# Modulation-weight loads moved from the sync queue to the GpSimd queue, with a new issue schedule and separate landing semaphores

A Trainium2 kernel in raw Bass, reviewed for correctness before it was run.

## The reference

~~~python
import jax, jax.numpy as jnp
from jax import lax
import numpy as np
D_MODEL = 1024
BATCH = 1
SEQ = 256
DEPTH = 2
DEC_BATCH = 1
DEC_SEQ = 256
PAST_LEN = 128
GRID_W = 64
Q_BLOCK = 128
ROPE_THETA = 10000.0
EPS = 1e-6
N_HEADS_A = 8
N_KV_HEADS_A = 2
HEAD_DIM_A = 64
N_HEADS_B = 8
QK_NOPE_DIM = 64
QK_ROPE_DIM = 32
V_DIM_B = 64
Q_LORA = 256
KV_LORA = 128
WIDTH_A = N_HEADS_A * HEAD_DIM_A
WIDTH_B = N_HEADS_B * V_DIM_B
D_MIX = WIDTH_A + WIDTH_B
KV_WIDTH_A = N_KV_HEADS_A * HEAD_DIM_A
D_IN = WIDTH_A + 2 * KV_WIDTH_A + Q_LORA + KV_LORA + QK_ROPE_DIM
D_FF = 2816
CONV_W = 3
N_MOD = 6
kernel_name = "hybrid_gqa_mla_convffn_encoder"
def rms_norm(x, g):
    xf = x.astype(jnp.float32)
    y = xf * lax.rsqrt(jnp.mean(xf * xf, axis=-1, keepdims=True) + EPS)
    return (y * g.astype(jnp.float32)).astype(x.dtype)
def axial_rope_tables(n_tokens, rot_dim):
    rows = n_tokens // GRID_W
    row = jnp.repeat(jnp.arange(rows, dtype=jnp.float32), GRID_W)
    col = jnp.tile(jnp.arange(GRID_W, dtype=jnp.float32), rows)
    quarter = rot_dim // 4
    inv_freq = ROPE_THETA ** (-jnp.arange(quarter, dtype=jnp.float32) / quarter)
    ang = jnp.stack([row, col], axis=-1)[:, :, None] * inv_freq
    return jnp.cos(ang), jnp.sin(ang)
def apply_axial_rope(x, cos, sin):
    d = x.shape[-1]
    q = d // 4
    s_len = x.shape[1]
    bshape = (1, s_len) + (1,) * (x.ndim - 3) + (2, q)
    c = cos.reshape(bshape)
    s = sin.reshape(bshape)
    xr = x.astype(jnp.float32).reshape(x.shape[:-1] + (2, 2, q))
    x1 = xr[..., 0, :]
    x2 = xr[..., 1, :]
    out = jnp.stack([x1 * c - x2 * s, x2 * c + x1 * s], axis=-2)
    return out.reshape(x.shape).astype(x.dtype)
def block_attention(q, k, v):
    b, s, hk, g, dk = q.shape
    dv = v.shape[-1]
    nb = s // Q_BLOCK
    scale = dk ** -0.5
    kf = k.astype(jnp.float32)
    vf = v.astype(jnp.float32)
    qb = q.astype(jnp.float32).reshape(b, nb, Q_BLOCK, hk, g, dk).transpose(1, 0, 2, 3, 4, 5)
    def one_block(qi):
        sc = jnp.einsum('bqhgd,bkhd->bhgqk', qi, kf) * scale
        p = jax.nn.softmax(sc, axis=-1)
        return jnp.einsum('bhgqk,bkhd->bqhgd', p, vf)
    o = lax.map(one_block, qb)
    return o.transpose(1, 0, 2, 3, 4, 5).reshape(b, s, hk, g, dv).astype(q.dtype)
def depthwise_conv_centred(u, w, bias):
    up = jnp.pad(u, ((0, 0), (1, 1), (0, 0)))
    s = u.shape[1]
    return up[:, 0:s] * w[0] + up[:, 1:s + 1] * w[1] + up[:, 2:s + 2] * w[2] + bias
def encoder_layer(x, mod, cos_a, sin_a, cos_b, sin_b, g_attn, w_in, g_q_a, g_k_a, g_cq, w_uq,
                  g_ckv, w_ukv, g_out_a, g_out_b, w_o, g_ffn, w_up, conv_w, conv_b, w_down):
    b, s, _ = x.shape
    shift_a, scale_a, gate_a, shift_f, scale_f, gate_f = jnp.split(mod[:, None, :], N_MOD, axis=-1)
    h = rms_norm(x, g_attn) * (1.0 + scale_a) + shift_a
    proj = h @ w_in
    idx = np.cumsum([WIDTH_A, KV_WIDTH_A, KV_WIDTH_A, Q_LORA, KV_LORA])
    q_a, k_a, v_a, c_q, c_kv, k_r = jnp.split(proj, [int(i) for i in idx], axis=-1)
    q_a = q_a.reshape(b, s, N_KV_HEADS_A, N_HEADS_A // N_KV_HEADS_A, HEAD_DIM_A)
    k_a = k_a.reshape(b, s, N_KV_HEADS_A, HEAD_DIM_A)
    v_a = v_a.reshape(b, s, N_KV_HEADS_A, HEAD_DIM_A)
    q_a = apply_axial_rope(rms_norm(q_a, g_q_a), cos_a, sin_a)
    k_a = apply_axial_rope(rms_norm(k_a, g_k_a), cos_a, sin_a)
    o_a = block_attention(q_a, k_a, v_a).reshape(b, s, WIDTH_A)
    q_b = (rms_norm(c_q, g_cq) @ w_uq).reshape(b, s, N_HEADS_B, QK_NOPE_DIM + QK_ROPE_DIM)
    q_nope, q_rope = jnp.split(q_b, [QK_NOPE_DIM], axis=-1)
    q_rope = apply_axial_rope(q_rope, cos_b, sin_b)
    kv = (rms_norm(c_kv, g_ckv) @ w_ukv).reshape(b, s, N_HEADS_B, QK_NOPE_DIM + V_DIM_B)
    k_nope, v_b = jnp.split(kv, [QK_NOPE_DIM], axis=-1)
    k_rope = apply_axial_rope(k_r, cos_b, sin_b)
    k_rope = jnp.broadcast_to(k_rope[:, :, None, :], (b, s, N_HEADS_B, QK_ROPE_DIM))
    q_full = jnp.concatenate([q_nope, q_rope], axis=-1)[:, :, :, None, :]
    k_full = jnp.concatenate([k_nope, k_rope], axis=-1)
    o_b = block_attention(q_full, k_full, v_b).reshape(b, s, WIDTH_B)
    o = jnp.concatenate([rms_norm(o_a, g_out_a), rms_norm(o_b, g_out_b)], axis=-1) @ w_o
    x = x + gate_a * o
    h = rms_norm(x, g_ffn) * (1.0 + scale_f) + shift_f
    u = depthwise_conv_centred(h @ w_up, conv_w, conv_b)
    val, gate = jnp.split(u, 2, axis=-1)
    y = (jax.nn.silu(gate) * val) @ w_down
    return x + gate_f * y
def encode(x, c, w_ada, b_ada, g_attn, w_in, g_q_a, g_k_a, g_cq, w_uq, g_ckv, w_ukv,
           g_out_a, g_out_b, w_o, g_ffn, w_up, conv_w, conv_b, w_down, g_final):
    n_tokens = x.shape[1]
    cos_a, sin_a = axial_rope_tables(n_tokens, HEAD_DIM_A)
    cos_b, sin_b = axial_rope_tables(n_tokens, QK_ROPE_DIM)
    c_act = jax.nn.silu(c)
    for l in range(DEPTH):
        mod = c_act @ w_ada[l] + b_ada[l]
        x = encoder_layer(x, mod, cos_a, sin_a, cos_b, sin_b, g_attn[l], w_in[l], g_q_a[l], g_k_a[l],
                          g_cq[l], w_uq[l], g_ckv[l], w_ukv[l], g_out_a[l], g_out_b[l], w_o[l],
                          g_ffn[l], w_up[l], conv_w[l], conv_b[l], w_down[l])
    return rms_norm(x, g_final)
def setup_inputs(seed: int = 0) -> dict:
    key = jax.random.key(seed)
    ks = jax.random.split(key, 24)
    f32 = jnp.float32
    def nrm(k, shape, scale):
        return jax.random.normal(k, shape, f32) * scale
    def gain(k, shape):
        return 1.0 + 0.02 * jax.random.normal(k, shape, f32)
    return {
        "x_prompt": nrm(ks[0], (BATCH, SEQ, D_MODEL), 1.0),
        "x_sample": nrm(ks[1], (DEC_BATCH, DEC_SEQ, D_MODEL), 1.0),
        "c_prompt": nrm(ks[2], (BATCH, D_MODEL), 1.0),
        "c_sample": nrm(ks[3], (DEC_BATCH, D_MODEL), 1.0),
        "w_ada": nrm(ks[4], (DEPTH, D_MODEL, N_MOD * D_MODEL), 0.02),
        "b_ada": nrm(ks[5], (DEPTH, N_MOD * D_MODEL), 0.01),
        "g_attn": gain(ks[6], (DEPTH, D_MODEL)),
        "w_in": nrm(ks[7], (DEPTH, D_MODEL, D_IN), D_MODEL ** -0.5),
        "g_q_a": gain(ks[8], (DEPTH, HEAD_DIM_A)),
        "g_k_a": gain(ks[9], (DEPTH, HEAD_DIM_A)),
        "g_cq": gain(ks[10], (DEPTH, Q_LORA)),
        "w_uq": nrm(ks[11], (DEPTH, Q_LORA, N_HEADS_B * (QK_NOPE_DIM + QK_ROPE_DIM)), Q_LORA ** -0.5),
        "g_ckv": gain(ks[12], (DEPTH, KV_LORA)),
        "w_ukv": nrm(ks[13], (DEPTH, KV_LORA, N_HEADS_B * (QK_NOPE_DIM + V_DIM_B)), KV_LORA ** -0.5),
        "g_out_a": gain(ks[14], (DEPTH, WIDTH_A)),
        "g_out_b": gain(ks[15], (DEPTH, WIDTH_B)),
        "w_o": nrm(ks[16], (DEPTH, D_MIX, D_MODEL), D_MIX ** -0.5),
        "g_ffn": gain(ks[17], (DEPTH, D_MODEL)),
        "w_up": nrm(ks[18], (DEPTH, D_MODEL, 2 * D_FF), D_MODEL ** -0.5),
        "conv_w": nrm(ks[19], (DEPTH, CONV_W, 2 * D_FF), CONV_W ** -0.5),
        "conv_b": nrm(ks[20], (DEPTH, 2 * D_FF), 0.01),
        "w_down": nrm(ks[21], (DEPTH, D_FF, D_MODEL), D_FF ** -0.5),
        "g_final": gain(ks[22], (D_MODEL,)),
    }
def reference(x_prompt, x_sample, c_prompt, c_sample, w_ada, b_ada, g_attn, w_in, g_q_a, g_k_a,
              g_cq, w_uq, g_ckv, w_ukv, g_out_a, g_out_b, w_o, g_ffn, w_up, conv_w, conv_b,
              w_down, g_final):
    y_prompt = encode(x_prompt, c_prompt, w_ada, b_ada, g_attn, w_in, g_q_a, g_k_a, g_cq, w_uq,
                      g_ckv, w_ukv, g_out_a, g_out_b, w_o, g_ffn, w_up, conv_w, conv_b, w_down,
                      g_final)
    y_sample = encode(x_sample, c_sample, w_ada, b_ada, g_attn, w_in, g_q_a, g_k_a, g_cq, w_uq,
                      g_ckv, w_ukv, g_out_a, g_out_b, w_o, g_ffn, w_up, conv_w, conv_b, w_down,
                      g_final)
    return (y_prompt, y_sample)
_drawn_inputs = setup_inputs
def setup_inputs(seed=0):
    import zlib
    import numpy as np
    out = dict(_drawn_inputs(seed))
    spreads = {}
    factors = {'g_attn': 8.0,
     'g_q_a': 8.0,
     'g_k_a': 8.0,
     'g_cq': 8.0,
     'g_ckv': 6.842,
     'g_out_a': 7.082,
     'g_out_b': 7.209,
     'g_ffn': 5.532,
     'conv_b': 8.0,
     'g_final': 2.821}
    for name, (base, spread) in spreads.items():
        noise = np.random.default_rng([zlib.crc32(name.encode()), seed]).standard_normal(out[name].shape)
        drawn = base * np.exp(spread * noise) if base else spread * noise
        out[name] = __import__('jax').numpy.asarray(drawn.astype(out[name].dtype))
    for name, factor in factors.items():
        out[name] = (out[name] * factor).astype(out[name].dtype)
    return out
~~~

## The kernel before

This version passed the check below.

Parts that the change does not touch are left out, as marked.

~~~python
from contextlib import ExitStack
import concourse.bass as bass
import numpy as np
from concourse import mybir
F32 = mybir.dt.float32
F32R = mybir.dt.float32r
ALU = mybir.AluOpType
ACT = mybir.ActivationFunctionType
AX_X = mybir.AxisListType.X
P = 128
D_MODEL = 1024
DEPTH = 2
SEQ = 256
NSEQ = 2
T = NSEQ * SEQ
TT = T // P
KD = D_MODEL // P
GRID_W = 64
THETA = 10000.0
EPS = 1e-6
HEADS = 8
HD = 64
KV_HEADS = 2
NOPE = 64
ROT = 32
QK_B = NOPE + ROT
Q_LORA = 256
KV_LORA = 128
D_FF = 2816
FT = D_FF // P
N_MOD = 6
C_CQ = 0
C_CKV = C_CQ + Q_LORA
C_KR = C_CKV + KV_LORA
C_Q = C_KR + ROT
C_K = C_Q + HEADS * HD
C_V = C_K + KV_HEADS * HD
D_IN = C_V + KV_HEADS * HD
CHUNKS = [(C_CQ, 256), (C_CKV, 160), (C_Q, 256), (C_Q + 256, 256), (C_K, 256)]
SLOT = 1024
RING = 4
GROUPS = [8, 8, 6]
S_IN = 0
S_UQ = S_IN + 2 * len(CHUNKS)
S_UKV = S_UQ + 4
S_WO = S_UKV + 2
S_FFN = S_WO + KD
S_UP, S_DOWN = [], []
# ... lines 49 to 53 left out
SLOTS = _at
ROUNDS = SLOTS // RING
assert SLOTS % RING == 0 and sum(GROUPS) == FT
PC_GATTN = 0
PC_GFFN = PC_GATTN + KD
PC_GOUT = PC_GFFN + KD
PC_GCQ = PC_GOUT + KD
PC_GCKV = PC_GCQ + 2
PC_BADA = PC_GCKV + 1
PC_CW = PC_BADA + N_MOD * KD
PC_CB = PC_CW + 3 * 2 * FT
NPC = PC_CB + 2 * FT
SHIFT_A, SCALE_A, GATE_A, SHIFT_F, SCALE_F, GATE_F = range(N_MOD)
UNITS = [("a", s, p + 4 * g, g == 0) for s in range(NSEQ) for p in range(4) for g in range(2)]
UNITS += [("b", s, h, True) for s in range(NSEQ) for h in range(HEADS)]
NU = len(UNITS)
QK_BLOCKS = [(0, 0, 4), (0, 4, 4), (1, 8, 2)]
ORDER = [(0, SCALE_A), (0, GATE_A), (0, SHIFT_F), (0, SCALE_F), (0, GATE_F),
         (1, SHIFT_A), (1, SCALE_A), (1, GATE_A), (1, SHIFT_F), (1, SCALE_F), (1, GATE_F)]
ADA_NUMBER = {v: n for n, v in enumerate(ORDER)}
ADA_RING = 4
def ada_plan():
    plan = [(("in", 0), 4, 2), (("in", 1), 8, 1), (("in", 2), 9, 1)]
    plan += [(("unit", i), S_WO - 1, 1) for i in range(1, 27, 3)]
    plan += [(("wo", m), S_WO + m, n) for m, n in enumerate([2, 1, 2, 1, 2, 1, 1, 1])]
    ups = [[1] * 8, [2, 1, 2, 1, 2, 1, 2, 1], [2, 2, 2, 2, 2, 1]]
    downs = [[0, 1, 1, 1, 1, 1, 1, 0], [0, 1, 1, 1, 1, 1, 1, 0], [0, 1, 1, 0, 1, 1, 1, 0]]
    for g in range(len(GROUPS)):
        plan += [(("up", g, i), S_UP[g] + 2 * i, n) for i, n in enumerate(ups[g])]
        plan += [(("down", g, m), S_DOWN[g] + m, n) for m, n in enumerate(downs[g])]
    plan = [((0,) + key, at, n) for key, at, n in plan]
    plan += [((1, "up", 0, i), SLOTS + S_UP[0] + 2 * i, 1) for i in range(GROUPS[0])]
    return plan
ADA_PLAN = ada_plan()
ADA_TAKES = {key: n for key, _, n in ADA_PLAN}
ADA_SLOT_AT = [0] * KD + [at for _, at, n in ADA_PLAN for _ in range(n)]
N_ADA = KD * len(ORDER)
assert len(ADA_SLOT_AT) == N_ADA, len(ADA_SLOT_AT)
AHEAD = 2 * RING
ADA_BEHIND = [ADA_SLOT_AT[k - ADA_RING] + (AHEAD if k >= KD + ADA_RING else RING - 1) for k in range(KD, N_ADA)]
LAST_BEFORE_WO = S_WO + 2 * RING - 2
ADA_BEHIND = [LAST_BEFORE_WO if a < S_WO + AHEAD and ADA_SLOT_AT[k + KD - ADA_RING] == S_WO - 1 else a
              for k, a in enumerate(ADA_BEHIND)]
ADA_BEHIND = [max(ADA_BEHIND[:k + 1]) for k in range(len(ADA_BEHIND))]
assert ADA_BEHIND[-1] < DEPTH * SLOTS
LAG_P, LAG_O = 2, 3
NORM_WARM = 14
WARM_UP = {-1: 14, 0: 12, 1: 8, 2: 6}
STATS_AT_UNIT = {12: (0, 0), 20: (0, 1), 28: (1, 0)}
NORM_A_AT = 24
def plan_banks(L, count):
    use = {}
    def take(key, bank):
        use[key] = (bank, count[bank])
        count[bank] += 1
    take("norm1", 6)
    take("rstd1", 6)
    for c in range(len(CHUNKS)):
        for t in range(TT):
            take(("proj", c, t), t)
    for j in range(3):
        take(("lat", j), 4 + j)
    for s in range(4):
        for t in range(TT):
            take(("uq", s, t), t)
    for s in range(2):
        for t in range(TT):
            take(("ukv", s, t), t)
    take("kat", 7)
    pairs = 0
    for i in range(-1, NU + LAG_O):
        if i + 1 < NU and UNITS[i + 1][3]:
            take(("qt", i + 1), 4 + pairs % 2)
            pairs += 1
        if 0 <= i < NU:
            take(("s", i), i % 3)
        if 0 <= i - LAG_P < NU:
            take(("pt", i - LAG_P), 3)
        if 0 <= i - LAG_O < NU:
            take(("o", i - LAG_O), 6 + (i - LAG_O) % 2)
    for k in range(KD):
# ... lines 135 to 138 left out
    take("rstd2", 6)
    for g, n in enumerate(GROUPS):
        for i in range(n):
            take(("up", g, i, 0), 2 * (i % 2))
# ... lines 143 to 146 left out
USES = [1, 1, 0, 0, 0, 0, 0, 1]
USE = [plan_banks(L, USES) for L in range(DEPTH)]
def encoder_kernel(nc, x_t, c_t, c_rows, w_slots, shift_slots, ada_slots, params, g_qk, g_fin, tables, ident_d, y_t):
    ctx = ExitStack()
    with ctx:
        base = [16512]
        def sem(name):
            return ctx.enter_context(nc.semaphore(name))
# ... lines 155 to 166 left out
        a_lo = put("a_lo", [P, 8, T], F32R)
        w_raw = put("w_raw", [P, RING, SLOT])
        w_hi = put("w_hi", [P, RING, SLOT], F32R)
        w_lo = put("w_lo", [P, RING, SLOT], F32R)
        ada_raw = put("ada_raw", [P, 4, SLOT])
        c_all = put("c_all", [P, NSEQ, SLOT])
        ada_prod = put("ada_prod", [P, SLOT])
# ... lines 174 to 204 left out
        kb = put("kb", [P, TT, HEADS, QK_B], at=at_h + 12288)
        vb = put("vb", [P, TT, HEADS * HD], at=at_h + 24576)
        ct_hi = put("ct_hi", [P, 3, T], F32R, at=at_act)
        ct_lo = put("ct_lo", [P, 3, T], F32R, at=at_act + 6144)
        prob = put("prob", [P, 3, 2, SEQ], at=at_act + 2048)
        prob_t = put("prob_t", [P, 2, 2, SEQ], at=at_act + 16384)
        qk_t = put("qk_t", [P, 2, T], at=at_act + 20480)
        ka_t = put("ka_t", [P, T], at=at_act + 24576)
        qa_t = put("qa_t", [P, 2, 2, SEQ], at=at_act + 12288)
        qb_tmp = put("qb_tmp", [P, TT, HEADS, ROT], at=at_act + 26624)
        junk_o = put("junk_o", [P, 512], at=at_act)
        shift_row = put("shift_row", [NSEQ, SLOT], at=at_o)
        xn = put("xn", [P, 2, T], at=at_o)
        hf = put("hf", [P, 2, T], at=at_o + 4096)
        sq_x = put("sq_x", [P, 2, T], at=at_o + 10240)
        sq_qk = put("sq_qk", [P, TT, 4 * HD], at=at_o)
        rope_tmp = put("rope_tmp", [P, TT, 4 * HD], at=at_o + 4096)
        junk = put("junk", [P, 512], at=at_o + 14336)
        u_sb = put("u_sb", [P, 2, 2, T], at=at_proj)
        sil = put("sil", [P, 2, T], at=at_proj + 8192)
        af = put("af", [P, 2, T], at=at_proj + 12288)
        ps = ctx.enter_context(nc.psum_tensor("ps", [P, 8, 512], F32))
        def qk_stat(r, h0, nh):
            return st_qk[:, r, :].rearrange("p (t h) -> p t h", t=TT)[:, :, h0:h0 + nh]
        cos_a = tab[:, 0, 0:2 * HD].rearrange("p (e d) -> p e d", e=2)
        sin_a = tab[:, 1, 0:2 * HD].rearrange("p (e d) -> p e d", e=2)
        cos_b = tab[:, 0, 2 * HD:].rearrange("p (e d) -> p e d", e=2)
        sin_b = tab[:, 1, 2 * HD:].rearrange("p (e d) -> p e d", e=2)
        c_landed = sem("c_landed")
        shift0_landed = [sem(f"shift0_landed{k}") for k in range(2)]
        row_ready = sem("row_ready")
        loaded = sem("loaded")
        raw_landed = [sem(f"raw_landed{j}") for j in range(RING)]
        raw_free = sem("raw_free")
        hi_done = sem("hi_done")
        split_done = sem("split_done")
        slot_free = sem("slot_free")
        ada_landed = [sem(f"ada_landed{j}") for j in range(4)]
        ada_used = sem("ada_used")
        mod_ready = sem("mod_ready")
        c_ready = sem("c_ready")
        c_rows_ready = sem("c_rows_ready")
        full = [sem(f"bank_full{b}") for b in range(8)]
        free = [sem(f"bank_free{b}") for b in range(8)]
        const_ready = sem("const_ready")
        ssum_ready = sem("ssum_ready")
        rstd_ready = sem("rstd_ready")
        root_ready = sem("root_ready")
        xn_ready = sem("xn_ready")
        h_hi_ready = sem("h_hi_ready")
        h_ready = sem("h_ready")
        sq_q = sem("sq_q")
        lat_sq = sem("lat_sq")
        lat_ready = sem("lat_ready")
        ct_hi_ready = sem("ct_hi_ready")
        ct_ready = sem("ct_ready")
        qk_sq = sem("qk_sq")
        qk_ms = sem("qk_ms")
        qk_root = sem("qk_root")
        qk_ready = sem("qk_ready")
        kr_ready = sem("kr_ready")
        ka_ready = sem("ka_ready")
        b_ready = sem("b_ready")
        qt_ready = sem("qt_ready")
        max_ready = sem("max_ready")
        exp_ready = sem("exp_ready")
        pt_ready = sem("pt_ready")
        o_root = sem("o_root")
        o_ready = sem("o_ready")
        ot_hi_ready = sem("ot_hi_ready")
        ot_ready = sem("ot_ready")
        x_upd = sem("x_upd")
        sq_ready = sem("sq_ready")
        mid_tap = sem("mid_tap")
        taps_done = sem("taps_done")
        sil_ready = sem("sil_ready")
        af_ready = sem("af_ready")
# ... lines 282 to 288 left out
            return USE[L][key][1]
        def wait_full(eng, L, key, plus=0):
            eng.wait_ge(full[bank(key)], n_use(L, key) + 1 + plus)
        def wait_free(eng, L, key, plus=0):
            n = n_use(L, key) + plus
            if type(n) is not int or n > 0:
                eng.wait_ge(free[bank(key)], n)
        def rot_view(ap, f):
            return ap.rearrange("p t (s f d) -> p t s f d", s=2, f=2)[:, :, :, f, :]
        block = ctx.enter_context(nc.Block())
        N_LOADS = 7
        @block.sync
        def _(sp):
            def load_ada(n_vec, kt):
                sp.wait_ge(ada_used, 8 * n_vec + kt + 1)
                sp.dma_start(ada_raw[:, kt % 4, :], ada_slots[8 * n_vec + kt]).then_inc(ada_landed[kt % 4], 16)
            def load_slot(n):
                j = n % RING
                sp.wait_ge(raw_free, n + 1)
                sp.dma_start(w_raw[:, j, :], w_slots[n]).then_inc(raw_landed[j], 16)
            sp.dma_start(cact[:], c_t).then_inc(c_landed, 16)
            sp.dma_start(c_all[:], c_rows).then_inc(c_landed, 16)
            for half in range(2):
                for kt in range(2):
                    load_ada(0, 4 * half + kt)
                sp.dma_start(shift0[:, 4 * half:4 * half + 4, :],
                             shift_slots[4 * half:4 * half + 4].rearrange("k p n -> p k n")
                             ).then_inc(shift0_landed[half], 16)
                for kt in range(2, 4):
                    load_ada(0, 4 * half + kt)
                sp.dma_start(x[:, 4 * half:4 * half + 4, :], x_t[:, 4 * half:4 * half + 4, :]).then_inc(loaded, 16)
            sp.dma_start(par[:], params).then_inc(loaded, 16)
            sp.dma_start(gqk[:], g_qk).then_inc(loaded, 16)
            sp.dma_start(gfin[:], g_fin).then_inc(loaded, 16)
            sp.dma_start(tab[:], tables).then_inc(loaded, 16)
            sp.dma_start(ident[:], ident_d).then_inc(loaded, 16)
            for n in range(DEPTH * SLOTS):
                load_slot(n)
                for k in range(KD, N_ADA):
                    if ADA_BEHIND[k - KD] == n:
                        load_ada(k // KD, k % KD)
            for k in range(KD):
                sp.wait_ge(y_done, k + 1)
                sp.dma_start(y_t[:, k, :], x[:, k, :]).then_inc(stored, 16)
            sp.wait_ge(stored, 16 * KD)
        @block.gpsimd
        def _(pool):
            nc.gpsimd.memset(ones[:], 1.0)
            nc.gpsimd.memset(eps[:], EPS)
            nc.gpsimd.drain()
            pool.sem_inc(const_ready, 1)
            pool.sem_inc(raw_free, RING)
            pool.wait_ge(c_ready, 1)
            def lo_slot(j, n):
                pool.wait_ge(hi_done, n + 1)
                nc.gpsimd.tensor_tensor(w_lo[:, j, :], w_raw[:, j, :], w_hi[:, j, :].bitcast(F32), ALU.subtract)
                nc.gpsimd.drain()
                pool.sem_inc(raw_free, 1)
                pool.sem_inc(split_done, 1)
            def lo_rounds(L, r0, r1):
                with pool.Fori(0, r1 - r0) as r:
                    for j in range(RING):
                        lo_slot(j, RING * r + (L * SLOTS + RING * r0 + j))
            for L in range(DEPTH):
                lo_rounds(L, 0, S_WO // RING)
                for s in range(S_WO, S_WO + 3):
                    lo_slot(s % RING, L * SLOTS + s)
                pool.wait_ge(kr_ready, L + 1)
                wait_b = ("uq", 3, TT - 1)
                pool.wait_ge(free[bank(wait_b)], n_use(L, wait_b) + 1)
                for t in range(TT):
                    for f in range(2):
                        nc.gpsimd.tensor_tensor(rot_view(qb_tmp[:, t], f), rot_view(qb[:, t, :, NOPE:], 1 - f),
                                                rot_view(sin_b[:, t % 2:t % 2 + 1, :], f).broadcast_to(
                                                    [P, HEADS, 2, ROT // 4]), ALU.mult)
                nc.gpsimd.drain()
                for t in range(TT):
                    nc.gpsimd.tensor_tensor(qb[:, t, :, NOPE:], qb[:, t, :, NOPE:],
                                            cos_b[:, t % 2:t % 2 + 1, :].broadcast_to([P, HEADS, ROT]), ALU.mult)
                    nc.gpsimd.tensor_copy(kb[:, t, :, NOPE:], kr_rot[:, t:t + 1, :].broadcast_to([P, HEADS, ROT]))
                nc.gpsimd.drain()
                nc.gpsimd.tensor_tensor(qb[:, :, :, NOPE:], qb[:, :, :, NOPE:], qb_tmp[:], ALU.add)
                nc.gpsimd.drain()
                pool.sem_inc(b_ready, 1)
                lo_slot((S_WO + 3) % RING, L * SLOTS + S_WO + 3)
                lo_rounds(L, S_WO // RING + 1, ROUNDS)
        @block.tensor
        def _(pe):
            mm = nc.tensor.matmul
            pe.sem_inc(slot_free, RING - 1)
            def slot(L, s):
                pe.wait_ge(split_done, L * SLOTS + s + 1)
                return s % RING
            def product(out, stat, mov, first, last, release=0):
                hh = mm(out, stat[0], mov[0], start=first, stop=False)
                hl = mm(out, stat[0], mov[1], start=False, stop=False)
                if release >= 1:
                    hh.then_inc(slot_free, 1)
                if release >= 2:
                    hl.then_inc(slot_free, 1)
                return mm(out, stat[1], mov[0], start=False, stop=last)
# ... lines 390 to 392 left out
            def norm_sums(L, half):
                n = 2 * L + half
                last_norm = L == DEPTH
                next_key = None if last_norm else [("proj", 0, 0), ("up", 0, 0, 0)][half]
                used = USES[6] if last_norm else n_use(L, f"norm{half + 1}")
                pe.wait_ge(ssum_ready, n + 1)
                if used > 0:
# ... lines 400 to 417 left out
            def out_tile(L, m, ks, release):
                j = slot(L, S_WO + m)
                if 0 in ks:
                    wait_free(pe, L, ("wo", m))
# ... lines 422 to 456 left out
            for L in range(DEPTH):
                norm_sums(L, 0)
                for c, (col, width) in enumerate(CHUNKS):
                    if c == len(CHUNKS) - 1:
                        pe.wait_ge(lat_ready, L + 1)
# ... lines 462 to 472 left out
                    if c == 0:
                        for k in range(KD):
# ... lines 475 to 477 left out
                            for t in range(TT):
                                if k == 0:
                                    wait_free(pe, L, ("proj", c, t))
                                last = part(k, t, k == 0, k == KD - 1, int(k == 0 and t == 0))
                                if k == KD - 1:
                                    last.then_inc(full[t], 1)
                    else:
                        for t in range(TT):
                            wait_free(pe, L, ("proj", c, t))
                            for k in range(KD):
                                if t == 0 and k % 4 == 0:
                                    halves[k // 4] = slot(L, S_IN + 2 * c + k // 4)
                                last = part(k, t, k == 0, k == KD - 1, 2 * int(k == 0 and t == 0))
                            last.then_inc(full[t], 1)
                width = 2 * QK_B
                for s in range(4):
# ... lines 494 to 496 left out
                    for t in range(TT):
                        wait_free(pe, L, ("uq", s, t))
                        for k in range(2):
                            last = product(ps[:, t, 0:width], [r[:, k, t * P:t * P + P] for r in (ct_hi, ct_lo)],
                                           [r[:, j, k * width:(k + 1) * width] for r in (w_hi, w_lo)], k == 0, k == 1,
                                           (1 + int(s == 0)) * int(k == 0 and t == 0))
                        last.then_inc(full[t], 1)
                pe.wait_ge(ct_ready, 3 * L + 3)
# ... lines 505 to 515 left out
                for i in range(-1, NU + LAG_O):
                    if i + 1 < NU and UNITS[i + 1][3]:
                        group, s, h, _ = UNITS[i + 1]
                        b = bank(("qt", i + 1))
                        wait_free(pe, L, ("qt", i + 1))
                        if group == "b" and UNITS[i][0] == "a":
                            pe.wait_ge(b_ready, L + 1)
                        for q in range(2):
                            if group == "a":
                                last = nc.tensor.transpose(ps[:, b, q * P:q * P + P],
                                                           proj[:, 2 * s + q, C_Q + h * P:C_Q + h * P + P], ident[:])
                            else:
                                nc.tensor.transpose(ps[0:QK_B, b, q * P:q * P + P], qb[:, 2 * s + q, h, :], ident[:])
                                last = nc.tensor.transpose(ps[0:QK_B, b, SEQ + q * P:SEQ + q * P + P],
# ... lines 530 to 534 left out
                    if 0 <= i < NU:
# ... lines 536 to 541 left out
                        for q in range(2):
                            if group == "a":
                                st, mv = qa_t[:, buf, h // 4, q * P:q * P + P], ka_t[:, s * SEQ:(s + 1) * SEQ]
                            else:
                                st, mv = qk_t[0:QK_B, buf, q * P:q * P + P], qk_t[0:QK_B, buf, SEQ:2 * SEQ]
                            last = mm(ps[:, i % 3, q * SEQ:(q + 1) * SEQ], st, mv, start=True, stop=True)
# ... lines 548 to 558 left out
                    if 0 <= i - LAG_O < NU:
# ... lines 560 to 564 left out
                        for q in range(2):
                            for k in range(2):
                                if group == "a":
                                    v = proj[:, 2 * s + k, C_V + HD * (h // 4):C_V + HD * (h // 4) + HD]
                                else:
                                    v = vb[:, 2 * s + k, h * HD:(h + 1) * HD]
                                last = mm(ps[:, b, q * HD:(q + 1) * HD], prob_t[:, u % 2, k, q * P:q * P + P], v,
# ... lines 572 to 585 left out
                norm_sums(L, 1)
                for g, n in enumerate(GROUPS):
                    peeled = 0
                    if g == 0:
                        peeled = 1
                        for k in range(KD):
                            pe.wait_ge(h_ready, 16 * L + 8 + k + 1)
                            for j in range(2):
# ... lines 594 to 597 left out
                                last = product(ps[:, bank(key), :], [r[:, j, k * P:k * P + P] for r in (w_hi, w_lo)],
                                               [r[:, k, :] for r in (h_hi, h_lo)], k == 0, k == KD - 1,
                                               int((k == 0 and j == 0) or (k == KD - 1 and j > 0)))
                                if k == KD - 1:
                                    last.then_inc(full[bank(key)], 1)
                        for j in range(2, RING):
                            key = ("up", 0, 1, j - 2)
                            slot(L, S_UP[0] + j)
# ... lines 606 to 609 left out
                            last.then_inc(full[bank(key)], 1)
                    with pe.Fori(peeled, n // 2) as it:
                        for e in range(2):
                            for half in range(2):
                                key = ("up", g, e, half)
                                pe.wait_ge(split_done, 4 * it + (L * SLOTS + S_UP[g] + 2 * e + half + 1))
                                wait_free(pe, L, key, it)
                                j = (S_UP[g] + 2 * e + half) % RING
                                for k in range(KD):
                                    last = product(ps[:, bank(key), :],
# ... lines 620 to 630 left out
        def _(act):
            A = nc.scalar.activation
# ... lines 633 to 643 left out
            def make_h(L, half):
                sh, sc = (SHIFT_A, SCALE_A) if half == 0 else (SHIFT_F, SCALE_F)
                act.wait_ge(mod_ready, max(ADA_NUMBER[(L, sc)], ADA_NUMBER.get((L, sh), 0)) + 2)
                for k in range(KD):
# ... lines 648 to 663 left out
            def split_hi(L, s):
                n = L * SLOTS + s
                if n < DEPTH * SLOTS:
                    hi_slot(n % RING, n, 16 * (n // RING + 1))
            def stats(g, s):
                for t in (2 * s, 2 * s + 1):
# ... lines 670 to 696 left out
            for L in range(DEPTH):
                root_of_norm(n_use(L, "norm1") + 1, 2 * L)
                make_h(L, 0)
                split_hi(L, 3)
                for c, (col, width) in enumerate(CHUNKS):
                    for t in range(TT):
                        wait_full(act, L, ("proj", c, t))
# ... lines 704 to 739 left out
                for s in range(2):
                    for t in range(TT):
                        wait_full(act, L, ("ukv", s, t))
                        if s == 0:
                            nc.scalar.copy(kb[:, t, :, 0:NOPE],
                                           ps[:, t, :].rearrange("p (h d) -> p h d", h=HEADS)).then_inc(free[t], 1)
                        else:
                            nc.scalar.copy(vb[:, t, :], ps[:, t, :]).then_inc(free[t], 1)
                    if s == 0:
# ... lines 749 to 755 left out
                for i in range(-1, NU):
                    if i + 1 < NU and UNITS[i + 1][3]:
                        u = i + 1
                        b, buf = bank(("qt", u)), QT_BUF(u)
# ... lines 760 to 763 left out
                        if UNITS[u][0] == "a":
                            for g in range(KV_HEADS):
                                nc.scalar.copy(qa_t[64 * g:64 * g + 64, buf, g, :], ps[64 * g:64 * g + 64, b, 0:SEQ])
                        else:
                            nc.scalar.copy(qk_t[0:QK_B, buf, :], ps[0:QK_B, b, :])
                        nc.scalar.drain()
                        act.sem_inc(free[b], 1)
                        act.sem_inc(qt_ready, 1)
                    if i >= 0:
                        d = HD if UNITS[i][0] == "a" else QK_B
                        act.wait_ge(max_ready, L * NU + i + 1)
                        if i >= 3:
# ... lines 776 to 795 left out
                for k in range(LAG_O, KD):
                    output_hi(L, k)
                split_hi(L, S_WO + 3)
                for m in range(KD):
                    n = KD + 2 * KD * L + m
# ... lines 801 to 803 left out
                    if m < KD - 1:
                        split_hi(L, S_WO + 4 + m)
                root_of_norm(n_use(L, "norm2") + 1, 2 * L + 1)
                prepare(ACT.Silu)
                make_h(L, 1)
                split_hi(L, S_WO + 4 + KD - 1)
                for g, n in enumerate(GROUPS):
                    first = sum(GROUPS[:g])
                    with act.Fori(0, n // 2) as it:
                        for e in range(2):
                            tile = L * FT + first + e
                            for half in range(2):
                                ft = 2 * it + (half * FT + first + e)
                                key = ("up", g, e, half)
                                act.wait_ge(full[bank(key)], it + (n_use(L, key) + 1))
                                A(u_sb[:, e, half, :], ps[:, bank(key), :], ACT.Identity,
                                  bias=par[:, L, bass.ds(ft + PC_CB, 1)],
                                  scale=par[:, L, bass.ds(ft + (PC_CW + 2 * FT), 1)]).then_inc(mid_tap, 1)
                            act.wait_ge(taps_done, 2 * it + (tile + 1))
                            A(sil[:, e, :], u_sb[:, e, 1, :], ACT.Silu).then_inc(sil_ready, 1)
                            act.wait_ge(af_ready, 2 * it + (tile + 1))
                            nc.scalar.copy(a_hi[:, bass.ds(2 * it + e, 1), :], af[:, e:e + 1, :]).then_inc(a_hi_ready, 1)
                            for half in range(2):
                                n0 = L * SLOTS + S_UP[g] + 4 + 2 * e + half
                                hi_slot(n0 % RING, RING * it + n0, 16 * it + 16 * (n0 // RING + 1))
                    if g < len(GROUPS) - 1:
                        with act.Fori(0, KD // 4) as it:
                            for e in range(4):
                                n0 = L * SLOTS + S_DOWN[g] + 4 + e
                                hi_slot(n0 % RING, RING * it + n0, 16 * it + 16 * (n0 // RING + 1))
                    else:
                        for m in range(KD):
                            if m < KD - 1:
                                split_hi(L, S_DOWN[g] + 4 + m)
                            if m == KD - 1:
                                prepare(ACT.Sqrt)
                            n = KD + 2 * KD * L + KD + m
                            act.wait_ge(x_upd, 2 * KD * L + KD + m + 1)
                            act.wait_ge(sq_q, n - 1)
                            square_x(m, n)
            root_of_norm(USES[6] + 1, 2 * DEPTH)
        @block.vector
        def _(dve):
            V = nc.vector
            taken = [KD]
            def ada_at(L, key):
                for _ in range(ADA_TAKES.get((L,) + key, 0)):
                    ada_slot(taken[0] // KD, taken[0] % KD)
                    taken[0] += 1
            def ada_slot(n, j):
                dve.wait_ge(ada_landed[j % 4], 16 * (2 * n + j // 4 + 1))
                L, v = ORDER[n]
                for s in range(NSEQ):
                    V.scalar_tensor_tensor(out=ada_prod[:], in0=ada_raw[:, j % 4, :], scalar=1.0, in1=c_all[:, s, :],
                                           op0=ALU.mult, op1=ALU.mult, accum_out=mod[:, L, v, j, s:s + 1])
                    V.drain()
                dve.sem_inc(ada_used, 1)
                if j == KD - 1:
                    if n == 0:
                        dve.wait_ge(loaded, 16 * N_LOADS)
                    finish(L, v, mod[:, L, v, :, :])
            def finish(L, v, total):
                m = mod[:, L, v, :, :]
                bias = par[:, L, PC_BADA + v * KD:PC_BADA + (v + 1) * KD]
                V.tensor_tensor(m, total, bias.rearrange("p (k o) -> p k o", o=1).broadcast_to([P, KD, NSEQ]), ALU.add)
                V.drain()
                if v in (SCALE_A, SCALE_F):
                    g0 = PC_GATTN if v == SCALE_A else PC_GFFN
                    V.tensor_scalar(m, m, 1.0, None, ALU.add)
                    V.drain()
                    V.tensor_tensor(m, m, par[:, L, g0:g0 + KD].rearrange("p (k o) -> p k o", o=1).broadcast_to(
                        [P, KD, NSEQ]), ALU.mult)
                    V.drain()
                dve.sem_inc(mod_ready, 1)
            def root_inverse(n):
                dve.wait_ge(root_ready, n + 1)
                V.reciprocal(rstd[:], root[:])
                V.drain()
                dve.sem_inc(rstd_ready, 1)
            def normalise(L, half):
                if half == 0:
                    for g in range(KV_HEADS):
                        V.memset(qa_t[64 - 64 * g:128 - 64 * g, :, g, :], 0.0)
                root_inverse(2 * L + half)
                wait_full(dve, L, f"rstd{half + 1}")
                def lo(k):
                    n = 16 * L + 8 * half + k
                    dve.wait_ge(h_hi_ready, n + 1)
                    V.tensor_tensor(h_lo[:, k, :], hf[:, k % 2, :], h_hi[:, k, :].bitcast(F32),
# ... lines 893 to 923 left out
            def update_x(L, key, k, v, plus=0, done=True):
                wait_full(dve, L, key, plus)
                for s in range(NSEQ):
                    c = slice(s * SEQ, (s + 1) * SEQ)
                    if type(k) is int:
                        xs, gate = x[:, k, c], mod[:, L, v, k, s:s + 1]
                    else:
                        xs, gate = x[:, bass.ds(k, 1), c], mod[:, L, v, bass.ds(k, 1), s]
                    V.scalar_tensor_tensor(out=xs, in0=ps[:, bank(key), c], scalar=gate, in1=xs,
# ... lines 933 to 935 left out
                if done:
                    dve.sem_inc(x_upd, 1)
            dve.sem_inc(ada_used, 4)
            dve.wait_ge(c_rows_ready, 1)
            V.memset(ssum[:], 0.0)
# ... lines 941 to 949 left out
            for L in range(DEPTH):
# ... lines 951 to 978 left out
                V.tensor_tensor(kr_rot[:], kr_rot[:], kr_tmp[:], ALU.add).then_inc(kr_ready, 1)
                for n, (w, h0, nh) in enumerate(QK_BLOCKS, len(QK_BLOCKS) * L):
                    dve.wait_ge(qk_sq, n + 1)
                    V.tensor_reduce(out=qk_stat(0, h0, nh),
# ... lines 983 to 1020 left out
                for i in range(NU + LAG_O):
                    if i < NU:
                        d = HD if UNITS[i][0] == "a" else QK_B
                        wait_full(dve, L, ("s", i))
                        V.tensor_reduce(out=mx[:, i, :], in_=ps[:, i % 3, :].rearrange("p (q k) -> p q k", q=2),
# ... lines 1026 to 1038 left out
                    if 0 <= i - LAG_O < NU:
# ... lines 1040 to 1042 left out
                        wait_full(dve, L, ("o", u))
                        col = h * HD + (512 if group == "b" else 0)
                        V.tensor_tensor(o_sb[:, 2 * s:2 * s + 2, col:col + HD],
                                        ps[:, b, 0:2 * HD].rearrange("p (q d) -> p q d", q=2),
# ... lines 1047 to 1068 left out
                normalise(L, 1)
                for g, n in enumerate(GROUPS):
                    first = sum(GROUPS[:g])
                    def tile(i, quad):
# ... lines 1073 to 1103 left out
                    for m in range(KD):
                        update_x(L, ("down", g, m), m, GATE_F, done=g == len(GROUPS) - 1)
                        if g == len(GROUPS) - 1 and m >= 1:
                            add_square(n_sq + m - 1)
                        ada_at(L, ("down", g, m))
                add_square(n_sq + KD - 1)
                dve.sem_inc(ssum_ready, 1)
            assert taken[0] == N_ADA, taken
            root_inverse(2 * DEPTH)
            dve.wait_ge(full[6], USES[6] + 2)
# ... lines 1114 to 1116 left out
_BLOCKS = [u for u in range(NU) if UNITS[u][3]]
def _block_of(u):
    return max(n for n, first in enumerate(_BLOCKS) if first <= u)
def QT_BUF(u):
    return _block_of(u) % 2
def QT_DONE(L, u):
    return L * len(_BLOCKS) + _block_of(u) + 1
def QT_LAST_READER(u):
    n = _block_of(u)
    return _BLOCKS[n - 1] - 1 if n >= 2 else None
def _tables():
    out = []
# ... lines 1129 to 1141 left out
def _pack(inp):
# ... lines 1143 to 1150 left out
    ada = ada[[L for L, _ in ORDER], [v for _, v in ORDER]].reshape(-1, P, SLOT)
    slots = np.zeros((DEPTH, SLOTS, P, SLOT), np.float32)
    w_in = f["w_in"]
    wa, kva = HEADS * HD, KV_HEADS * HD
# ... lines 1155 to 1161 left out
    w_in = w_in[:, :, order]
    for c, (col, width) in enumerate(CHUNKS):
        v = w_in[:, :, col:col + width].reshape(DEPTH, 2, 4, P, width).transpose(0, 1, 3, 2, 4)
        slots[:, S_IN + 2 * c:S_IN + 2 * c + 2, :, 0:4 * width] = v.reshape(DEPTH, 2, P, 4 * width)
# ... lines 1166 to 1170 left out
    def by_column_tile(w, k):
        n = w.shape[2] // P
        return w.reshape(DEPTH, k, P, n, P).transpose(0, 3, 2, 1, 4).reshape(DEPTH, n, P, k * P)
    slots[:, S_WO:S_WO + KD] = by_column_tile(f["w_o"], KD)
    up = by_column_tile(f["w_up"], KD)
    first = 0
    for g, n in enumerate(GROUPS):
        s = S_UP[g]
        slots[:, s:s + 2 * n:2] = up[:, first:first + n]
# ... lines 1180 to 1188 left out
    ins = {
        "x_t": x_t, "c_t": c_t, "c_rows": c_rows, "w_slots": slots.reshape(DEPTH * SLOTS, P, SLOT),
        "shift_slots": shift, "ada_slots": ada,
        "params": np.concatenate(par, -1), "g_qk": np.broadcast_to(gqk, (P, *gqk.shape)),
        "g_fin": _columns(f["g_final"], KD), "tables": _tables(), "ident": np.eye(P, dtype=np.float32),
    }
    return {k: np.ascontiguousarray(v) for k, v in ins.items()}
def kernel(**inputs):
    import concourse.bacc as bacc
    from concourse.bass_utils import run_bass_kernel_spmd
    arrays = _pack(inputs)
    nc = bacc.Bacc("TRN2", target_bir_lowering=False, num_devices=1)
    args = [nc.dram_tensor(k, v.shape, F32, kind="ExternalInput").ap() for k, v in arrays.items()]
    y = nc.dram_tensor("y_t", (P, KD, T), F32, kind="ExternalOutput").ap()
# ... lines 1203 to 1207 left out
~~~

## The change

The sync queue should carry only the main weight-slot stream, so the modulation (ada) slots after the first vector are now loaded by GpSimd. Each load is placed right behind the `lo_slot` call that `ADA_BEHIND` names, three slots past the point where its ring place was last used, with the attention-time loads kept early. The GpSimd weight loop is unrolled so that the slot number is a Python integer. The later loads get their own four landing semaphores, so that the sync and GpSimd queues never increment the same one.

~~~diff
--- before.py
+++ after.py
@@ -88,13 +88,10 @@
 ADA_TAKES = {key: n for key, _, n in ADA_PLAN}
 ADA_SLOT_AT = [0] * KD + [at for _, at, n in ADA_PLAN for _ in range(n)]
 N_ADA = KD * len(ORDER)
 assert len(ADA_SLOT_AT) == N_ADA, len(ADA_SLOT_AT)
-AHEAD = 2 * RING
-ADA_BEHIND = [ADA_SLOT_AT[k - ADA_RING] + (AHEAD if k >= KD + ADA_RING else RING - 1) for k in range(KD, N_ADA)]
-LAST_BEFORE_WO = S_WO + 2 * RING - 2
-ADA_BEHIND = [LAST_BEFORE_WO if a < S_WO + AHEAD and ADA_SLOT_AT[k + KD - ADA_RING] == S_WO - 1 else a
-              for k, a in enumerate(ADA_BEHIND)]
+ADA_BEHIND = [min(S_WO + 2, ADA_SLOT_AT[k - ADA_RING] + 3) if ADA_SLOT_AT[k - ADA_RING] < S_WO + 4 and k < KD + 17
+              else ADA_SLOT_AT[k - ADA_RING] + 3 for k in range(KD, N_ADA)]
 ADA_BEHIND = [max(ADA_BEHIND[:k + 1]) for k in range(len(ADA_BEHIND))]
 assert ADA_BEHIND[-1] < DEPTH * SLOTS
 LAG_P, LAG_O = 2, 3
 NORM_WARM = 14
@@ -239,8 +236,9 @@
         hi_done = sem("hi_done")
         split_done = sem("split_done")
         slot_free = sem("slot_free")
         ada_landed = [sem(f"ada_landed{j}") for j in range(4)]
+        ada_later_landed = [sem(f"ada_later_landed{j}") for j in range(4)]
         ada_used = sem("ada_used")
         mod_ready = sem("mod_ready")
         c_ready = sem("c_ready")
         c_rows_ready = sem("c_rows_ready")
@@ -323,11 +321,8 @@
             sp.dma_start(tab[:], tables).then_inc(loaded, 16)
             sp.dma_start(ident[:], ident_d).then_inc(loaded, 16)
             for n in range(DEPTH * SLOTS):
                 load_slot(n)
-                for k in range(KD, N_ADA):
-                    if ADA_BEHIND[k - KD] == n:
-                        load_ada(k // KD, k % KD)
             for k in range(KD):
                 sp.wait_ge(y_done, k + 1)
                 sp.dma_start(y_t[:, k, :], x[:, k, :]).then_inc(stored, 16)
             sp.wait_ge(stored, 16 * KD)
@@ -338,18 +333,23 @@
             nc.gpsimd.drain()
             pool.sem_inc(const_ready, 1)
             pool.sem_inc(raw_free, RING)
             pool.wait_ge(c_ready, 1)
+            def load_ada(n_vec, kt):
+                pool.wait_ge(ada_used, 8 * n_vec + kt + 1)
+                pool.dma_start(ada_raw[:, kt % 4, :], ada_slots[8 * n_vec + kt]).then_inc(ada_later_landed[kt % 4], 16)
             def lo_slot(j, n):
                 pool.wait_ge(hi_done, n + 1)
                 nc.gpsimd.tensor_tensor(w_lo[:, j, :], w_raw[:, j, :], w_hi[:, j, :].bitcast(F32), ALU.subtract)
                 nc.gpsimd.drain()
                 pool.sem_inc(raw_free, 1)
                 pool.sem_inc(split_done, 1)
+                for k in range(KD, N_ADA):
+                    if ADA_BEHIND[k - KD] == n:
+                        load_ada(k // KD, k % KD)
             def lo_rounds(L, r0, r1):
-                with pool.Fori(0, r1 - r0) as r:
-                    for j in range(RING):
-                        lo_slot(j, RING * r + (L * SLOTS + RING * r0 + j))
+                for n in range(L * SLOTS + RING * r0, L * SLOTS + RING * r1):
+                    lo_slot(n % RING, n)
             for L in range(DEPTH):
                 lo_rounds(L, 0, S_WO // RING)
                 for s in range(S_WO, S_WO + 3):
                     lo_slot(s % RING, L * SLOTS + s)
@@ -850,9 +850,12 @@
                 for _ in range(ADA_TAKES.get((L,) + key, 0)):
                     ada_slot(taken[0] // KD, taken[0] % KD)
                     taken[0] += 1
             def ada_slot(n, j):
-                dve.wait_ge(ada_landed[j % 4], 16 * (2 * n + j // 4 + 1))
+                if n == 0:
+                    dve.wait_ge(ada_landed[j % 4], 16 * (j // 4 + 1))
+                else:
+                    dve.wait_ge(ada_later_landed[j % 4], 16 * (2 * (n - 1) + j // 4 + 1))
                 L, v = ORDER[n]
                 for s in range(NSEQ):
                     V.scalar_tensor_tensor(out=ada_prod[:], in0=ada_raw[:, j % 4, :], scalar=1.0, in1=c_all[:, s, :],
                                            op0=ALU.mult, op1=ALU.mult, accum_out=mod[:, L, v, j, s:s + 1])
~~~

## The check

The check is the build for the chip, then a run in the instruction-level simulator with its race detector on. The run must end, and the outputs must be finite and agree with the reference within bounds. The ways it can end:

A. it passes
B. a data race: two accesses to the same memory (SBUF, PSUM or DRAM) that nothing orders, a PSUM bank conflict among them
C. a semaphore race: a wait that different increments can meet, or an increment or clear that is not ordered with a wait and can change what the wait sees
D. deadlock or hang: instructions wait on each other for ever, whether the build finds the cycle, the simulator stops, or the run times out
E. NaN or inf turns up in an output or on the way
F. wrong values: finite, but they differ from the reference by more than the check allows
G. a read of memory that was never written or still holds another tile's data, or an access out of bounds
H. the build refuses the kernel: no space, an operand or instruction that the hardware rules do not allow, or a check of the builder such as low-precision accumulation
I. the chip stops the program with an error

## The review, before the run

**Landing semaphores.** Sync loads k = 0..7 into `ada_landed`, two per ring place. DVE waits for `16 * (j // 4 + 1)`, so 16 then 32. GpSimd loads k = 8..87 into `ada_later_landed`. DVE waits for `16 * (2 * (n - 1) + j // 4 + 1)`, which starts at 16 for n = 1 and ends at 320 for n = 10. That is twenty loads per place, so the counts match. Each semaphore has one issuing queue and one load in flight.

**`ada_raw` reuse.** Load k waits `ada_used >= k + 1`. DVE gives 4 at the start and 1 per consumed slot after a drain, so load k follows the use of slot k-4. This orders the write after the read, also where GpSimd overwrites a place that sync filled. No race found.

**Unrolled weight loop.** `lo_slot(n % RING, n)` visits the same slots with the same `hi_done`, `raw_free` and `split_done` counts. `n` is now always an integer, so `ADA_BEHIND[k - KD] == n` is a valid comparison. Layer 1 slot numbers include `L * SLOTS`, so nothing is issued twice.

**Build.** Four more semaphores are few against the 256 on the core, of which some are reserved. The tile base of 16512 leaves the 16 KiB descriptor scratch clear. Shapes and dtypes of the loads are unchanged.

**What GpSimd now blocks on.** The Trainium skill's DMA page says that DMA engines do not wait on semaphores; the issuing sequencer does. So `pool.wait_ge(ada_used, ...)` stops everything that follows on GpSimd. That includes the later `lo_slot` calls and the rotary step that ends in `pool.sem_inc(b_ready, 1)`. Sync had no such duty.

**The schedule in numbers.** S_WO = 16. Slots k = 8, 9 are used at 4, k = 10 at 8 and k = 11 at 9. Slots k = 12..20 are used at units 1, 4, 7, 10, 13, 16, 19, 22, 25, all with `at` = 15. From k = 21 they belong to the output projection. The new `ADA_BEHIND` gives:

- k = 8..11: 3. These wait only for the first vector's uses, which need no weights.
- k = 12, 13: 7; k = 14: 11; k = 15: 12. The needed weight slots are already split, so these look safe.
- k = 16..24: `min(18, 15 + 3)` = 18, since `k < KD + 17` means k < 25.
- k = 25, 26: 19, and so on.

All of k = 16..24 are therefore issued inside `lo_slot` for n = 18. That is the last trip of `for s in range(S_WO, S_WO + 3)`, ahead of `pool.wait_ge(kr_ready, L + 1)` and the rotary work.

Loads 16..20 wait for units 1, 4, 7, 10 and 13, which are group "a" and can run. Load 21 waits `ada_used >= 22`, that is 4 + 18 uses, so slot 17 must be consumed. The plan puts that at unit 16.

DVE reaches unit 16 only after `wait_full(dve, L, ("s", i))` for i = 15. PE at i = 15 first prepares unit 16. `UNITS[16]` is "b" and `UNITS[15]` is "a", so PE executes `pe.wait_ge(b_ready, L + 1)` before the scores of unit 15. `b_ready` comes only from GpSimd, after the loads it is stuck in.

The cycle is GpSimd (`ada_used` 22) → DVE (scores of unit 15) → PE (`b_ready` 1) → GpSimd. Loads 22..24, which wait for units 19, 22 and 25, would be stuck in the same way. The call of `ada_at` for units is not shown, but no placement inside the unit loop lets unit 16's use come before iteration 15.

The earlier code also held these loads back, behind slot 22, but on sync, where the wait could not delay `b_ready`.

**Least trusted place.** The cap `min(S_WO + 2, ...)` with `k < KD + 17`. Only k ≤ 20 may stand ahead of the rotary step.

**Numerics.** The arithmetic is unchanged.

Chances: A 3%, B 1%, C 1%, D 92%, E 0.5%, F 0.5%, G 0.5%, H 1%, I 0.5%.

Forecast: D

## The result

The version deadlocked.

~~~text
DeadlockException: Deadlock detected!
simulate(): machine quiescent with 14 timeline(s) still parked — deadlock:
  core 0 I-10315: parked on SemWait { wait: SyncWait { sync_type: semaphore, id: 125, ant_name: Some("bank_full0"), wait_mode: sem_ge_imm, wait_value: Some(18), wait_reg: None }, receive_overhead_ns: 7 }
  core 0 I-10316: parked on DeviceAcquire { device: Engine { engine: DVE, component: WAIT_STAGE }, role: OTHER, parts: DeviceParts { mask: 65535, mode: 0 } }
  core 0 I-186: parked on SemWait { wait: SyncWait { sync_type: semaphore, id: 109, ant_name: Some("raw_free"), wait_mode: sem_ge_imm, wait_value: Some(24), wait_reg: None }, receive_overhead_ns: 0 }
  core 0 I-2683: parked on DeviceAcquire { device: Engine { engine: PE, component: WAIT_STAGE }, role: OTHER, parts: DeviceParts { mask: 65535, mode: 0 } }
  core 0 I-2683: parked on SemWait { wait: SyncWait { sync_type: semaphore, id: 159, ant_name: Some("b_ready"), wait_mode: sem_ge_imm, wait_value: Some(1), wait_reg: None }, receive_overhead_ns: 29 }
  core 0 I-2684: parked on DeviceAcquire { device: Engine { engine: PE, component: WAIT_STAGE }, role: OTHER, parts: DeviceParts { mask: 65535, mode: 0 } }
  core 0 I-2685: parked on DeviceAcquire { device: Engine { engine: PE, component: WAIT_STAGE }, role: OTHER, parts: DeviceParts { mask: 65535, mode: 0 } }
  core 0 I-2686: parked on DeviceAcquire { device: Engine { engine: PE, component: WAIT_STAGE }, role: OTHER, parts: DeviceParts { mask: 65535, mode: 0 } }
  core 0 I-2688: parked on DeviceAcquire { device: Engine { engine: PE, component: WAIT_STAGE }, role: OTHER, parts: DeviceParts { mask: 65535, mode: 0 } }
  core 0 I-654: parked on SemWait { wait: SyncWait { sync_type: semaphore, id: 121, ant_name: Some("ada_used"), wait_mode: sem_ge_imm, wait_value: Some(22), wait_reg: None }, receive_overhead_ns: 8 }
  core 0 I-7776: parked on SemWait { wait: SyncWait { sync_type: semaphore, id: 129, ant_name: Some("bank_full4"), wait_mode: sem_ge_imm, wait_value: Some(6), wait_reg: None }, receive_overhead_ns: 4 }
  Core 0: PL waits for DVE, DVE waits for PE, PE waits for PL.
  The program has branches, so an instruction said to be still to come may never run.
  Core 0: PL is stuck at I-654 (DMACopy, kernel.py:339): ada_used (Sem121) is 21 and must be >= 22. DVE I-10344 (Drain, just before kernel.py:1028) would add 1, but comes 21 instructions after I-10315, where DVE is stuck; 70 more instructions would add to it.
[cut]
~~~

## The repair

A later version passed the same check. Against the failing version:

~~~diff
--- before.py
+++ after.py
@@ -83,20 +83,20 @@
         plan += [(("down", g, m), S_DOWN[g] + m, n) for m, n in enumerate(downs[g])]
     plan = [((0,) + key, at, n) for key, at, n in plan]
     plan += [((1, "up", 0, i), SLOTS + S_UP[0] + 2 * i, 1) for i in range(GROUPS[0])]
     return plan
 ADA_PLAN = ada_plan()
 ADA_TAKES = {key: n for key, _, n in ADA_PLAN}
 ADA_SLOT_AT = [0] * KD + [at for _, at, n in ADA_PLAN for _ in range(n)]
 N_ADA = KD * len(ORDER)
 assert len(ADA_SLOT_AT) == N_ADA, len(ADA_SLOT_AT)
-ADA_BEHIND = [min(S_WO + 2, ADA_SLOT_AT[k - ADA_RING] + 3) if ADA_SLOT_AT[k - ADA_RING] < S_WO + 4 and k < KD + 17
-              else ADA_SLOT_AT[k - ADA_RING] + 3 for k in range(KD, N_ADA)]
+ADA_BEHIND = [ADA_SLOT_AT[k - ADA_RING] + 3 for k in range(KD, N_ADA)]
+ADA_ATTENTION = range(KD + 2 * ADA_RING, KD + 17)
 ADA_BEHIND = [max(ADA_BEHIND[:k + 1]) for k in range(len(ADA_BEHIND))]
 assert ADA_BEHIND[-1] < DEPTH * SLOTS
 LAG_P, LAG_O = 2, 3
 NORM_WARM = 14
 WARM_UP = {-1: 14, 0: 12, 1: 8, 2: 6}
 STATS_AT_UNIT = {12: (0, 0), 20: (0, 1), 28: (1, 0)}
 NORM_A_AT = 24
 def plan_banks(L, count):
     use = {}
@@ -338,19 +338,19 @@
                 pool.wait_ge(ada_used, 8 * n_vec + kt + 1)
                 pool.dma_start(ada_raw[:, kt % 4, :], ada_slots[8 * n_vec + kt]).then_inc(ada_later_landed[kt % 4], 16)
             def lo_slot(j, n):
                 pool.wait_ge(hi_done, n + 1)
                 nc.gpsimd.tensor_tensor(w_lo[:, j, :], w_raw[:, j, :], w_hi[:, j, :].bitcast(F32), ALU.subtract)
                 nc.gpsimd.drain()
                 pool.sem_inc(raw_free, 1)
                 pool.sem_inc(split_done, 1)
                 for k in range(KD, N_ADA):
-                    if ADA_BEHIND[k - KD] == n:
+                    if ADA_BEHIND[k - KD] == n and k not in ADA_ATTENTION:
                         load_ada(k // KD, k % KD)
             def lo_rounds(L, r0, r1):
                 for n in range(L * SLOTS + RING * r0, L * SLOTS + RING * r1):
                     lo_slot(n % RING, n)
             for L in range(DEPTH):
                 lo_rounds(L, 0, S_WO // RING)
                 for s in range(S_WO, S_WO + 3):
                     lo_slot(s % RING, L * SLOTS + s)
                 pool.wait_ge(kr_ready, L + 1)
@@ -364,18 +364,21 @@
                 nc.gpsimd.drain()
                 for t in range(TT):
                     nc.gpsimd.tensor_tensor(qb[:, t, :, NOPE:], qb[:, t, :, NOPE:],
                                             cos_b[:, t % 2:t % 2 + 1, :].broadcast_to([P, HEADS, ROT]), ALU.mult)
                     nc.gpsimd.tensor_copy(kb[:, t, :, NOPE:], kr_rot[:, t:t + 1, :].broadcast_to([P, HEADS, ROT]))
                 nc.gpsimd.drain()
                 nc.gpsimd.tensor_tensor(qb[:, :, :, NOPE:], qb[:, :, :, NOPE:], qb_tmp[:], ALU.add)
                 nc.gpsimd.drain()
                 pool.sem_inc(b_ready, 1)
+                if L == 0:
+                    for k in ADA_ATTENTION:
+                        load_ada(k // KD, k % KD)
                 lo_slot((S_WO + 3) % RING, L * SLOTS + S_WO + 3)
                 lo_rounds(L, S_WO // RING + 1, ROUNDS)
         @block.tensor
         def _(pe):
             mm = nc.tensor.matmul
             pe.sem_inc(slot_free, RING - 1)
             def slot(L, s):
                 pe.wait_ge(split_done, L * SLOTS + s + 1)
                 return s % RING
~~~

## Which parts matter

Each of these was run through the same check:

- only the part of the repair at lines 92 to 93 (from `ADA_BEHIND = [min(S_WO + 2, ADA_SLOT_AT[k - ADA_RING] + 3) if ADA_SLOT`) of the failing version: deadlocked, as before
- the repair without its part at lines 347 to 347 (from `if ADA_BEHIND[k - KD] == n:`) of the failing version: deadlocked, as before
- the repair without its part at lines 373 to 373 (from `lo_slot((S_WO + 3) % RING, L * SLOTS + S_WO + 3)`) of the failing version: deadlocked, as before

## Why

**The fault.** GpSimd runs its program in order, and a wait in front of one of its DMAs stops everything after it. The change puts `pool.wait_ge(ada_used, 8 * n_vec + kt + 1)` inside `lo_slot`, at a place where the awaited event needs work that GpSimd does later.

With S_WO = 16, slots k = 12..20 carry `at` = 15. The loads that take over their ring places, k = 16..24, therefore get `ADA_BEHIND` = 18. All nine stand inside `lo_slot` for n = 18, the last trip of `for s in range(S_WO, S_WO + 3)`.

**Code order on each engine.**

- GpSimd: the nine loads, then `pool.wait_ge(kr_ready, L + 1)`, the rotary work, and `pool.sem_inc(b_ready, 1)`.
- PE at i = 15: `UNITS[16]` is "b" and `UNITS[15]` is "a", so `pe.wait_ge(b_ready, L + 1)` comes before the scores of unit 15.
- DVE: `wait_full(dve, L, ("s", i))` for i = 15 comes before the ada slot that the plan gives to unit 16.

**How the message arises.** `ada_used` starts at 4. Units 1, 4, 7, 10 and 13 consume k = 12..16, which makes 17 slots used and a count of 21. Load k = 21 has n_vec = 2 and kt = 5, so it needs 22. That is the GpSimd line of the report.

The missing increment is unit 16's use of k = 17. DVE cannot reach it. Bank 0 has 1 + 5 + 4 + 2 = 12 uses before the units, and units 0, 3, 6, 9 and 12 add five, so unit 15 waits for 18, the printed `bank_full0` value. PE owes those scores and is parked on `b_ready` 1. GpSimd owes `b_ready` and sits at load 21.

ACT's wait is a consequence. `bank_full4` 6 fits unit 16's transposes: bank 4 had one `lat` use and four earlier pairs. Sync's wait is another. Slots 0..18 are split, so `raw_free` is 4 + 19 = 23, and slot 23 needs 24.

**The repair.** It takes k = 16..24 (`ADA_ATTENTION`) out of `lo_slot` and issues them just after `pool.sem_inc(b_ready, 1)`, for L = 0 only. No load that waits for the unit loop then stands before `b_ready`, so PE's wait can be met. The cycle itself is gone, so this is a cure and not a silenced check.

**What the part runs show.**

- Lines 92 to 93 alone still deadlock. For k < 25 every `ADA_SLOT_AT[k - ADA_RING]` is at most 15, so `min(S_WO + 2, ...)` never cut a value, and the new formula yields the same list. The part matters only because it defines `ADA_ATTENTION`. Keeping the old formula beside that definition should do as well (not run).
- Without the exclusion at line 347 the nine loads still stand in `lo_slot`, ahead of `b_ready`.
- Without the loads at line 373 nobody issues k = 16. DVE needs `ada_later_landed[0]` at 48, while k = 8 and k = 12 supply only 32. By the code this is a different deadlock.

The exclusion and the late loads are thus both needed. The separate landing semaphores, the DVE waits on them and the unrolled loop stay unchanged in the passing version and have no part in the fault.

**Not settled.** The messages of the part runs are not printed, so which waits they stopped on is derived from the code.

## On a chip

It would most likely hang there too (not run on a chip): the Trainium skill's DMA page says that a DMA's semaphore wait is held by the issuing sequencer before dispatch, so GpSimd would stop at the same load and never reach `b_ready`. The cycle follows from program order and semaphore counts in the code, not from a rule of the checker.

## The review in hindsight

The forecast was right, and the report confirms the cycle link by link: `ada_used` 22 on GpSimd, unit 15's scores on DVE, `b_ready` 1 on PE. The deciding step was under "What GpSimd now blocks on": the wait moved from sync, which does not signal `b_ready`, to the engine that must still give `b_ready`. Counting the uses up to unit 13 then fixed load 21 as the first one stuck.

One flaw is real. "Least trusted place. The cap `min(S_WO + 2, ...)` with `k < KD + 17`" blames an expression that changes nothing. The review's own line `min(18, 15 + 3)` = 18 shows both arms equal, and for every k < 25 the plain `ADA_SLOT_AT[k - ADA_RING] + 3` is at most 18. Deleting the cap alone left the deadlock. The place to distrust was the issue point: loads at slot 18 in `lo_slot`, ahead of the rotary work.

## What to carry to other kernels

When a DMA moves to another issuing engine, its wait moves too and stops everything later in that engine's program. List what that engine still has to signal after the wait, and check that the awaited event does not need any of it.
Compute a schedule expression for the values it actually receives before blaming or trusting it. Here a `min` that looked like the cause never changed a number, and removing it alone did not help.
